# A change to a kernel

A Trainium2 kernel in raw Bass. Each change is traced through the code before it is run; then its result is given, and at the end why.

## The inputs

From the reference program:

~~~python
D_MODEL = 1024
BATCH = 1
SEQ = 512
DEPTH = 1
GRID_W = 64
CTX_LEN = 256
N_MIXERS = 4
D_FF = 4 * D_MODEL
N_MOD = 6
EPS = 1e-6
CONV_W = 3
HG_HEAD_DIM = 128
HG_HEADS = D_MODEL // HG_HEAD_DIM
HG_CHUNK = 32
S5_GROUP = 16
S5_GROUPS = D_MODEL // S5_GROUP
S5_STATE = 64
S5_DT_MIN = 1e-3
S5_DT_MAX = 1e-1
NA_HEADS = 16
NA_HEAD_DIM = D_MODEL // NA_HEADS
NA_ROWS = 8
NA_COLS = 16
NA_STRIP = 2 * NA_COLS
DEPTH_2 = 2
N_ATTN_HEADS = 8
HEAD_DIM = D_MODEL // 16
ATTN_DIM = N_ATTN_HEADS * HEAD_DIM
Q_BLOCK = 128
FORGET_BIAS_MEAN = 3.0
POOL_WINDOWS = (2, 4, 8, 16)
N_POOL_GROUPS = len(POOL_WINDOWS)
POOL_GROUP_DIM = D_MODEL // 8
POOL_DIM = N_POOL_GROUPS * POOL_GROUP_DIM
EVEN_IN_DIM = 3 * ATTN_DIM + N_ATTN_HEADS + POOL_DIM
EVEN_MIX_DIM = ATTN_DIM + POOL_DIM
CONV_DIM = D_MODEL
CONV_WIDTH = 31
D_FF_2 = 2816
FFN_CONV_WIDTH = 3
N_EVEN = (DEPTH_2 + 1) // 2
N_ODD = DEPTH_2 // 2
_drawn_inputs = setup_inputs
def setup_inputs(seed=0):
    out = dict(first_inputs(seed))
    for name, value in second_inputs(seed + 1).items():
        if name != "x":
            out[name + "_2"] = value
    return out
def setup_inputs(seed=0):
    import zlib
    import numpy as np
    out = dict(_drawn_inputs(seed))
    spreads = {}
    factors = {'norm_gains': 3.136,
     'even_q_norm_g_2': 6.268,
     'even_k_norm_g_2': 4.957,
     'odd_dw_b_2': 3.386,
     'odd_ln_b_2': 6.951,
     'ffn_conv_b_2': 3.341,
     'odd_norm_g_2': 3.405,
     'odd_ln_g_2': 3.218}
    for name, (base, spread) in spreads.items():
        noise = np.random.default_rng([zlib.crc32(name.encode()), seed]).standard_normal(out[name].shape)
        drawn = base * np.exp(spread * noise) if base else spread * noise
        out[name] = jnp.asarray(drawn.astype(out[name].dtype))
    for name, factor in factors.items():
        out[name] = (out[name] * factor).astype(out[name].dtype)
    return out
~~~

## The kernel

This version passes the check below. Parts that the changes do not touch are left out, as marked.

~~~python
from contextlib import ExitStack
import concourse.bass as bass
from concourse import mybir
F32 = mybir.dt.float32
F32R = mybir.dt.float32r
ALU = mybir.AluOpType
ACT = mybir.ActivationFunctionType
AX = mybir.AxisListType
ds = bass.ds
P = 128
T = 512
TB = T // P
D = 1024
DC = D // P
F1 = 4 * D
F2 = 2816
NG = F2 // P
HEADS, DH = 8, 64
WINDOWS = (2, 4, 8, 16)
# ... lines 20 to 29 stand in the diff
LN_EXP, SILU, SIGMOID = "natural_log_exp_and_others", "silu_and_others", "sigmoid_and_others"
U_SCIN, U_SCOUT, U_MLP = 0, 12, 16
U_EVEN = U_MLP + 32
U_EOUT = U_EVEN + 8
U_PW1 = U_EOUT + 4 + 34
U_PW2 = U_PW1 + 8
U_FFN = (U_EOUT + 4, U_PW2 + 4)
U_END = U_FFN[1] + 34
GROUPS = ((0, 4, 8), (4, 4, 8), (8, 3, 6))
ROWS, TILE_ROWS = {}, []
for _names in ([("ada_b", 48), ("gains", 32), ("sc_conv", 24), ("c", 8)],
               [("even_norm", 8), ("odd_norm", 8), ("dw_b", 8), ("ln_g", 8), ("ln_b", 8),
# ... lines 42 to 51 left out
TILE_COL = [sum(TILE_ROWS[:t]) for t in range(VT)]
# ... lines 53 to 56 left out
def summed(a):
    return (a // 2 + 1, (a + 1) // 2) if a < 8 else (a - 3, 4)
def window_mods(u):
# ... lines 60 to 68 stand in the diff
        base = (nc.sbuf_base + 63) // 64 * 64
        def at(name, kib, shape, dt=F32):
            return nc.alloc_sbuf_tensor_at(name, shape, dt, offset=base + int(kib * 1024))
        def sem(name):
            return ctx.enter_context(nc.semaphore(name))
        X = at("X", 0, [P, DC, T])
        XH = at("XH", 16, [P, DC, T], F32R)
        XL = at("XL", 32, [P, DC, T], F32R)
        OT = at("OT", 16, [P, TB, T])
        PS = at("PS", 24, [P, 4, T])
        HH = at("HH", 48, [P, 8, T], F32R)
        HL = at("HL", 64, [P, 8, T], F32R)
        VROW = at("VROW", 48, [P, VT, P])
        CR = at("CR", 48, [97, HEADS, T])
        UP = at("UP", 64, [P, 4, 16 + T])
        PA = at("PA", 72.5, [P, 2, 16 + T])
        RAW = at("RAW", 80, [P, 2, 8, UW])
        WH = at("WH", 96, [P, 2, 8, UW], F32R)
        WL = at("WL", 112, [P, 2, 8, UW], F32R)
        Y = at("Y", 128, [P, DC, T])
        XROW = at("XROW", 128, [P, TB, D])
        QK = at("QK", 128, [P, 8, T])
        UPAD = at("UPAD", 128, [P, DC, PADU + T])
        VCOL = at("VCOL", 145, [P, sum(TILE_ROWS)])
        MACC = at("MACC", 148.5, [P, 6 * D])
        SQT = at("SQT", 148.5, [P, 8, T])
        V = at("V", 164.5, [P, TB, T])
        CV = at("CV", 148.5, [P, DC, T])
        ARAW = at("ARAW", 172.5, [P, 2, 8, UW])
        FRAW = at("FRAW", 172.5, [P, 8, P])
# ... lines 99 to 106 stand in the diff
        PR = at("PR", 180.5, [P, 2, T])
        PT = at("PT", 188.5, [P, 2, T])
        TA = at("TA", 188.5, [P, 2, T])
        TF = at("TF", 192.5, [P, 2, T])
        CA = at("CA", 188.5, [8, 2, 256 + T])
        ZP = at("ZP", 196.5, [P, 2, 2 + T])
        R = at("R", 200.75, [P, T])
        SQ = at("SQ", 202.75, [P, T])
        IDENT = at("IDENT", 204.75, [P, P])
        ONES = at("ONES", 205.25, [P, P])
        BD = at("BD", 205.75, [P, P])
        MASK = at("MASK", 206.25, [P, P])
        small = at("small", 206.75, [P, 136])
# ... lines 120 to 125 stand in the diff
                VCOL[:, TILE_COL[t] + r + k:TILE_COL[t] + r + k + n]
        def sc_(k, n=1):
            return small[:, k:k + n]
        s_raw = [sem("unit_loaded_even"), sem("unit_loaded_odd")]
        s_gate = [sem("gate_columns_loaded_even"), sem("gate_columns_loaded_odd")]
        s_hi, s_lo = sem("half_unit_hi"), sem("half_unit_lo")
        s_mm, s_ev = sem("unit_multiplied"), sem("unit_banks_emptied")
        s_x, s_h = sem("input_chunk_ready"), sem("hidden_chunk_ready")
        s_xin = sem("x_rows_loaded")
        s_vin0, s_vin, s_vin2 = sem("first_vectors_loaded"), sem("vectors_loaded"), sem("bf_loaded")
        s_const, s_const0 = sem("constants_ready"), sem("constants_cleared")
        s_xt, s_xe, s_vt, s_ve = sem("x_turned"), sem("x_copied"), sem("vectors_turned"), sem("vectors_copied")
        s_cs, s_sm = sem("silu_c"), sem("small_vector_step")
# ... lines 139 to 142 left out
        s_ss, s_ln, s_r = sem("channel_sum"), sem("ln_of_sum"), sem("rms_ready")
        sp_t, sp_y, sp_h = sem("split_scaled"), sem("split_shifted"), sem("split_hi")
        s_pn = sem("postnorm_scaled")
        c_z, c_t, c_y, c_g, c_h = (sem("gconv_" + x) for x in ("cv", "centre", "taps", "gated", "hi"))
        m_r, m_f, m_h = (sem("mlp_" + x) for x in ("relu", "squared", "hi"))
        f_z, f_t, f_y, f_s, f_p, f_h = (sem("ffn_" + x) for x in ("z", "centre", "taps", "silu", "product", "hi"))
        s_fw, s_fh, s_fl, s_f = sem("forget_w"), sem("forget_w_hi"), sem("forget_w_lo"), sem("forget_logits")
        e_f, e_a, e_c, e_cr = sem("logit_biased"), sem("logit_act"), sem("cumsum_step"), sem("decay_rows")
        e_q, e_sq, s_hn, e_ln, e_r = (sem("qk_" + x) for x in ("chunk", "squared", "head_sum", "ln", "rms"))
        e_u, e_w = sem("pool_input"), sem("window_step")
        s_wp, e_mx, s_pm, e_ph = sem("pool_w"), sem("pool_mixed"), sem("pool_product"), sem("pool_hi")
        a_qk, a_row = sem("head_qk"), sem("head_decay_rows")
        a_s, a_min, a_e, a_rr = (sem("attn_" + x) for x in ("scores", "min", "exp", "recip"))
# ... lines 156 to 172 stand in the diff
        @block.sync
        def _(sp):
            def load(u, j, w, c0, k0=0, kn=8):
                if not (isinstance(u, int) and u < 2):
                    sp.wait_ge(s_lo, u * 2 - 2)
                sp.dma_start(RAW[:, j, 0:kn, :], w[:, k0:k0 + kn, ds(c0, UW)]).then_inc(s_raw[j], 16)
            def load_mod(a):
                if a in (3, 5, 7, 9):
                    sp.wait_ge(s_ap, summed(a - 2)[1])
                elif a >= 2:
                    sp.wait_ge(s_ad, summed(a - 2)[0])
                sp.dma_start(ARAW[:, a % 2], ada[:, :, a * UW:a * UW + UW]).then_inc(s_ar[a % 2], 16)
# ... lines 185 to 260 left out
            def feed_forward(layer):
                up, down = wview("ffn_w_up_2", layer), wview("ffn_w_down_2", layer)
                u = U_FFN[layer]
                for first, steps, kn in GROUPS:
# ... lines 265 to 267 left out
                    u += 2 * steps
                    with sp.Fori(0, 2) as it:
                        for j in range(2):
                            load(it * 2 + (u + j), j, down, it * (2 * UW) + j * UW, 2 * first, kn)
# ... lines 272 to 275 left out
            for n in range(DC):
                sp.wait_ge(s_lo, (U_PW1 + n) * 2 - 2)
                sp.dma_start(RAW[:, n % 2, :, 0:P], pw1[:, :, 0, n * P:n * P + P]).then_inc(s_raw[n % 2], 16)
                sp.dma_start(RAW[:, n % 2, :, P:UW], pw1[:, :, 1, n * P:n * P + P]).then_inc(s_gate[n % 2], 16)
            with sp.Fori(0, 2) as it:
# ... lines 281 to 291 stand in the diff
                pool.memset(m[:, :], v).then_inc(s_const0, 1)
            pool.memset(sc_(S_EPS), EPS).then_inc(s_const, 1)
            pool.wait_ge(s_const0, 4)
            pool.affine_select(out=IDENT[:, :], in_=IDENT[:, :], compare_op=ALU.not_equal, fill=1.0, base=0,
                               pattern=[[-1, P]], channel_multiplier=1).then_inc(s_const, 1)
            pool.affine_select(out=MASK[:, :], in_=MASK[:, :], compare_op=ALU.is_ge, fill=MASKED, base=0,
# ... lines 298 to 310 left out
            for g, w in enumerate(WINDOWS):
                src, have = UP[:, g, :], 1
                while have < w:
                    last = 2 * have == w
                    lo = 16 if last else 2 * have - 1
                    dst = PS[:, g, :] if last else PA[:, step % 2, lo:]
                    if step:
                        pool.wait_ge(e_w, step)
                    pool.tensor_tensor(dst, src[:, lo:], src[:, lo - have:16 + T - have], ALU.add).then_inc(e_w, 1)
                    src, have, step = PA[:, step % 2, :], 2 * have, step + 1
            for g, w in enumerate(WINDOWS):
                for t in range(w - 1):
                    pool.wait_ge(e_w, step)
                    pool.tensor_scalar(PS[:, g, t:t + 1], PS[:, g, t:t + 1], float(w) / (t + 1), 0.0,
                                       ALU.mult, ALU.add).then_inc(e_w, 1)
# ... lines 326 to 346 stand in the diff
                if half == 0:
                    if not (isinstance(u, int) and u < 2):
                        act.wait_ge(s_mm, u - 1)
                    act.wait_ge(s_raw[j], (u - j) * 8 + 16)
                    if isinstance(u, int) and U_PW1 <= u < U_PW2:
                        act.wait_ge(s_gate[j], (u - U_PW1 - j) * 8 + 16)
                a, b = (0, 4) if half == 0 else (4, kn)
                act.activation(WH[:, j, a:b, :], RAW[:, j, a:b, :], ACT.Copy).then_inc(s_hi, 1)
# ... lines 355 to 357 left out
            def square(stat, m, src):
# ... lines 359 to 480 left out
            with act.Fori(0, HEADS // 2) as pair:
# ... lines 482 to 486 left out
                for s in range(10):
# ... lines 488 to 494 left out
                    if s >= 2:
# ... lines 496 to 499 left out
                        act.activation(PT[:, k % 2, 0:n], PS_[:, 4 + k % 2, 0:n], ACT.Copy).then_inc(a_tc, 1)
            for c in range(4):
                act.wait_ge(a_ot, 16)
                act.activation(XH[:, c, :], PS_[:, c, :], ACT.Copy).then_inc(a_h, 1)
            for g in range(4):
                act.wait_ge(s_pm, g + 1)
                act.activation(XH[:, 4 + g, :], PS_[:, 4 + g, :], ACT.Copy, scale=col("pool_scale", g)).then_inc(e_ph, 1)
            for u in range(U_EOUT, U_EOUT + 4):
                if u < U_EOUT + 3:
                    hi_half(u + 2, u % 2, 0)
                    hi_half(u + 2, u % 2, 1)
                for c in range(2):
# ... lines 512 to 517 stand in the diff
                act.preload_act_table_set(SILU)
                for first, steps, kn in GROUPS:
                    with act.Fori(0, steps) as it:
                        for j, half in ((0, 0), (1, NG)):
                            hi_half(it * 2 + (u + 2 + j), j, 0)
                            for c in range(2):
                                z = it * 4 + (t0 + 4 * first + 2 * j + c + 1)
                                act.wait_ge(f_z, z)
                                if j == 1:
                                    act.wait_ge(f_s, it * 2 + (t0 // 2 + 2 * first + c + 1))
                                act.activation(TA[:, c, :], ZP[:, c, 2:T + 2], ACT.Identity,
                                               scale=col(f"fw{layer}2", it * 2 + (half + 2 * first + c)),
                                               bias=col(f"fb{layer}", it * 2 + (half + 2 * first + c))).then_inc(f_t, 1)
                            hi_half(it * 2 + (u + 2 + j), j, 1)
                            for c in range(2):
                                if j == 0:
                                    act.wait_ge(f_y, it * 8 + (2 * t0 + 8 * first + 3 + c))
                                    act.activation(TF[:, c, :], TA[:, c, :], ACT.Silu).then_inc(f_s, 1)
                                else:
                                    act.wait_ge(f_p, it * 2 + (t0 // 2 + 2 * first + c + 1))
                                    act.activation(HH[:, ds(it * 2 + c, 1), :], TF[:, c:c + 1, :], ACT.Copy).then_inc(f_h, 1)
                    u += 2 * steps
                    last = first + steps == 11
                    if not last:
                        with act.Fori(0, 2) as it:
                            for j in range(2):
                                hi_half(it * 2 + (u + 2 + j), j, 0)
                                hi_half(it * 2 + (u + 2 + j), j, 1)
# ... lines 546 to 551 stand in the diff
                                hi_half(v + 2, v % 2, 1)
                            if next_stat is not None:
                                for c in range(2):
                                    n = 2 * (v - u) + c
                                    square(next_stat, n, X[:, n, :])
                    u += 4
            split(3, "ffn_norm", 0)
            prep_late(U_FFN[0] + 1)
            feed_forward(0, ST_X3)
# ... lines 561 to 577 stand in the diff
                j = n % 2
                act.wait_ge(s_mm, U_PW1 + n + 1)
                if n >= 2:
                    act.wait_ge(g_u, n - 1)
# ... lines 582 to 609 stand in the diff
            act.activation(R[:, :], R[:, :], ACT.Exp, scale=-0.5).then_inc(n_r, 1)
            act.preload_act_table_set(SILU)
            for c in range(DC):
                act.wait_ge(n_t, c + 1)
                if c >= 2:
                    act.wait_ge(s_x, 48 + c - 1)
                act.activation(TF[:, c % 2, :], CV[:, c, :] if c else CP[:, 0, :], ACT.Silu, scale=col("ln_g", c),
                               bias=col("ln_b", c)).then_inc(n_a, 1)
                act.wait_ge(n_a, c + 1)
                act.activation(XH[:, c, :], TF[:, c % 2, :], ACT.Copy).then_inc(n_h, 1)
            act.preload_act_table_set(LN_EXP)
            for u in range(U_PW2, U_PW2 + 4):
                if u < U_PW2 + 3:
                    hi_half(u + 2, u % 2, 0)
                    hi_half(u + 2, u % 2, 1)
                for c in range(2):
                    n = 2 * (u - U_PW2) + c
                    square(ST_F1, n, X[:, n, :])
            rms(ST_F1, 1.0 / D)
# ... lines 629 to 637 stand in the diff
            def lo_half(u, j, half, kn=8):
                dve.wait_ge(s_hi, u * 2 + (half + 1))
                a, b = (0, 4) if half == 0 else (4, kn)
                tt(WL[:, j, a:b, :], RAW[:, j, a:b, :], WH[:, j, a:b, :].bitcast(F32), ALU.subtract).then_inc(s_lo, 1)
# ... lines 642 to 644 left out
            def clear_sum(stat):
                dve.memset(SQ[:, :], 0.0).then_inc(s_sqa, 1)
            def add_square(stat, m):
                dve.wait_ge(s_sqr, 8 * stat + m + 1)
                dve.wait_ge(s_sqa, 9 * stat + 1 + m)
                tt(SQ[:, :], SQ[:, :], TF[:, m % 2, :], ALU.add).then_inc(s_sqa, 1)
            def banks(j, c):
                return PS_[:, 2 * j + c, :]
            def mod_unit(a):
                dve.wait_ge(s_ar[a % 2], 16 * (a // 2 + 1))
                dst = MACC[:, a * UW:a * UW + UW]
# ... lines 656 to 662 left out
            def split(m, gs=None, gain=None, k=0):
                dve.wait_ge(s_r, (ST_X0, ST_X1, ST_X2, ST_F0, ST_X3, ST_F1)[m] + 1)
                def scaled(c):
# ... lines 666 to 693 left out
            def residual_window(u, j, n, stat=None, dst=X, first=False, prep=True):
                dve.wait_ge(s_mm, u + 1)
                for c in range(2):
                    d = dst[:, ds(n + c, 1), :] if not isinstance(n, int) else dst[:, n + c:n + c + 1, :]
                    src = PS_[:, 2 * j + c:2 * j + c + 1, :]
# ... lines 699 to 862 left out
            with dve.Fori(0, HEADS // 2) as pair:
                for h in range(2):
                    lo, hi = h * DH, h * DH + DH
# ... lines 866 to 896 left out
            def feed_forward(layer, next_stat):
# ... lines 898 to 900 left out
                for first, steps, kn in GROUPS:
                    with dve.Fori(0, steps) as it:
                        for j, half in ((0, 0), (1, NG)):
# ... lines 904 to 928 left out
                            if j == 1:
                                for c in range(2):
                                    n = it * 2 + c
                                    dve.wait_ge(f_h, it * 2 + (t0 // 2 + 2 * first + c + 1))
                                    tt(HL[:, ds(n, 1), :], TF[:, c:c + 1, :], HH[:, ds(n, 1), :].bitcast(F32),
                                       ALU.subtract).then_inc(s_h, 1)
                    u += 2 * steps
                    if first + steps < 11:
                        with dve.Fori(0, 2) as it:
                            for j in range(2):
                                residual_window(it * 2 + (u + j), j, it * 4 + 2 * j)
# ... lines 940 to 946 stand in the diff
            prep_late(U_FFN[0] + 1)
            feed_forward(0, ST_X3)
            split(4, gain="odd_norm")
            prep_late(U_PW1 + 1)
            dve.memset(UPAD[:, :, 0:PADU], 0.0).then_inc(s_zero, 1)
            def pw1_window(n):
                j = n % 2
                dve.wait_ge(s_mm, U_PW1 + n + 1)
                dve.wait_ge(g_s, n + 1)
                tt(UPAD[:, n, PADU:], PS_[:, 2 * j, :], TF[:, j, :], ALU.mult).then_inc(g_u, 1)
                dve.wait_ge(g_u, n + 1)
# ... lines 958 to 1016 stand in the diff
                    normed(c + 2)
            clear_sum(ST_F1)
            for u in range(U_PW2, U_PW2 + 4):
                residual_window(u, u % 2, 2 * (u - U_PW2), ST_F1)
# ... lines 1021 to 1029 stand in the diff
                if not (isinstance(u, int) and u < 2):
                    pe.wait_ge(s_ev, u - 1)
                for k in range(kn):
                    if k == 0 or k == 4:
                        pe.wait_ge(s_lo, u * 2 + (k // 4 + 1))
                    pe.wait_ge(ready, base_ + k + 1)
                    for c in range(2):
                        wh, wl = (w[:, j, k, c * P:c * P + P] for w in (WH, WL))
                        o = PS_[:, 2 * j + c, :]
                        pe.matmul(o, wh, mh[:, k, :], start=(k == 0), stop=False)
                        pe.matmul(o, wh, ml[:, k, :], start=False, stop=False)
                        mm = pe.matmul(o, wl, mh[:, k, :], start=False, stop=(k == kn - 1))
                mm.then_inc(s_mm, 1)
            def x_units(u0, n, base_):
                with pe.Fori(0, n // 2) as it:
                    for j in range(2):
                        product(it * 2 + (u0 + j), j, XH, XL, 8, s_x, base_)
            def h_units(u0, n, base_, kn=8):
                with pe.Fori(0, n // 2) as it:
                    for j in range(2):
                        product(it * 2 + (u0 + j), j, HH, HL, kn, s_h, base_)
            def channel_sum(stat):
# ... lines 1052 to 1055 left out
            def mod_product(a):
                pe.wait_ge(s_ar[a % 2], 16 * (a // 2 + 1))
                pe.wait_ge(s_cs, 1)
                for n in range(2):
                    for k in range(8):
                        mm = pe.matmul(PS_[:, COL_BANK, 2 * a + n:2 * a + n + 1], ARAW[:, a % 2, k, n * P:n * P + P],
# ... lines 1062 to 1065 left out
            for t in range(VT):
# ... lines 1067 to 1072 left out
                if t == 0:
                    pe.wait_ge(s_xin, 16)
                    for c in range(DC):
                        if c >= 4:
                            pe.wait_ge(s_xe, c - 3)
                        for b in range(TB):
                            tr = pe.transpose(PS_[:, c % 4, b * P:b * P + P], XROW[:, b, c * P:c * P + P], IDENT[:, :])
# ... lines 1080 to 1085 left out
            for n in (0, 1, 4, 5, 8, 9, 12, 13):
                mm = pe.matmul(PS_[:, COL_BANK, n:n + 1], MACC[:, n * P:n * P + P], ONES[:, 0:1], start=True, stop=True)
# ... lines 1088 to 1091 left out
            for u in range(12, 16):
                if u == 14:
                    pe.wait_ge(s_ad, 20)
                    pe.wait_ge(s_sm, 1)
                    for n in range(16, 48):
                        mm = pe.matmul(PS_[:, COL_BANK, n:n + 1], MACC[:, n * P:n * P + P], ONES[:, 0:1], start=True,
# ... lines 1098 to 1109 left out
            for k in range(8):
# ... lines 1111 to 1114 left out
                mm = pe.matmul(o, FL[:, k, :], XH[:, k, :], start=False, stop=(k == 7))
# ... lines 1116 to 1123 left out
            for j in range(2):
# ... lines 1125 to 1127 left out
                for b in range(TB):
                    o = PS_[:, 2 * j + b // 2, b % 2 * UW:b % 2 * UW + UW]
                    for k in range(8):
                        xh, xl = (x[:, k, b * P:b * P + P] for x in (XH, XL))
                        pe.matmul(o, xh, WH[:, j, k, :], start=(k == 0), stop=False)
                        pe.matmul(o, xl, WH[:, j, k, :], start=False, stop=False)
                        mm = pe.matmul(o, xh, WL[:, j, k, :], start=False, stop=(k == 7))
# ... lines 1135 to 1142 left out
            with pe.Fori(0, HEADS // 2) as pair:
                for s in range(11):
                    if s < 8:
# ... lines 1146 to 1150 left out
                        bank = PS_[:, S_BANKS[s % 4], :]
# ... lines 1152 to 1154 left out
                    if 2 <= s < 10:
# ... lines 1156 to 1159 left out
                        for b in range(k % 4 + 1):
                            tr = pe.transpose(PS_[:, 4 + k % 2, b * P:b * P + P], PR[:, k % 2, b * P:b * P + P], IDENT[:, :])
                        tr.then_inc(a_t, 1)
                    if s >= 3:
# ... lines 1164 to 1167 left out
                        for b in range(k % 4 + 1):
                            mm = pe.matmul(PS_[:, k % 2, 0:DH], PT[:, k % 2, b * P:b * P + P],
# ... lines 1170 to 1172 left out
            for c in range(4):
                for b in range(TB):
                    pe.transpose(PS_[:, c, b * P:b * P + P], OT[:, b, c * P:c * P + P], IDENT[:, :]).then_inc(a_ot, 1)
# ... lines 1176 to 1179 left out
            pe.wait_ge(s_x, 28)
            x_units(U_EOUT, 4, 24)
            channel_sum(ST_F0)
            def feed_forward(layer):
# ... lines 1184 to 1242 stand in the diff
        "odd_ln_g_2", "odd_ln_b_2", "odd_w_pw2_2", "ffn_norm_g_2", "ffn_w_up_2", "ffn_conv_w_2",
        "ffn_conv_b_2", "ffn_w_down_2"]
def kernel(**inputs):
# ... lines 1246 to 1258 left out
~~~

## The check

Each version is built for the chip and then run in the instruction-level simulator with its race detector on. The run must end, and the outputs must be finite and agree with the reference within bounds. A version can fail by a data race, a semaphore race, a deadlock, NaN or inf, wrong values, a read of memory that it has not written, or a refusal by the build. The simulator fills memory that was never written with NaN and refuses most reads of bytes that still belong to an earlier tile.

## Change 1, to the kernel above

~~~diff
--- before.py
+++ after.py
@@ -20,10 +20,11 @@
 WINDOW_STEPS = sum(w.bit_length() - 1 + w - 1 for w in WINDOWS)
 TAPS = 31
 PADU = TAPS - 1
-TAPS_PE = (3, 3, 3, 3, 3, 3, 6, 12)
+TAPS_PE = (0, 3, 4, 4, 4, 5, 8, 12)
 TAPS_ADD = (10, 10, 10, 10, 10, 10, 10, 9)
 TAPS_DVE = tuple(TAPS - a - b for a, b in zip(TAPS_PE, TAPS_ADD))
-RING = 8
+RING = 6
+POOL_SUMS = 4
 EPS = 1e-6
 UW = 256
 MASKED = 1e30
@@ -60,9 +61,9 @@
     first = 8 + u + (u + 2) // 3
     return range(first, first + (2 if u % 3 == 0 else 1))
 def scaled_tap(n, k):
-    return sum(TAPS_ADD[:n]) + n + k
+    return sum(TAPS_ADD[:n]) + k
 def added_tap(n, k):
-    return scaled_tap(n, k) - n - (1 if k >= 0 else 0)
+    return scaled_tap(n, k) - n - 1
 def program(nc, i, out):
     ctx = ExitStack()
     with ctx:
@@ -99,8 +100,10 @@
         FH = at("FH", 176.5, [P, 8, P], F32R)
         FL = at("FL", 180.5, [P, 8, P], F32R)
         DG = at("DG", 172.5, [P, 2, max(TAPS_PE), P])
+        PIVOT = at("PIVOT", 186.5, [P, T])
         CP = at("CP", 48, [P, 8, T])
         PRD = at("PRD", 64, [P, RING, T])
+        SQS = at("SQS", 76, [P, T])
         WP = at("WP", 184.5, [P, 4, P])
         QS = at("QS", 172.5, [97, 2, T])
         KS = at("KS", 176.5, [97, 2, T])
@@ -120,6 +123,8 @@
         PS_ = ctx.enter_context(nc.psum_tensor("PSUM", [P, 8, T], F32))
         ST_BANK, COL_BANK = 4, 5
         S_BANKS = (2, 3, 6, 7)
+        TURN_BANKS, LAST_BANKS = (6, 7, 4, 5), (2, 3, 6, 7)
+        TAP_BANKS, SUM_BANK, SQUARE_BANK = ((4, 5), (6, 7)), 0, 1
         def col(name, k=0, n=1):
             t, r = ROWS[name]
             return VCOL[:, ds(k + (TILE_COL[t] + r), n)] if not isinstance(k, int) else \
@@ -156,17 +161,17 @@
         a_t, a_tc, a_o, a_oe = (sem("attn_" + x) for x in ("turned", "copied", "out", "out_copied"))
         a_ot, a_h = sem("attn_out_turned"), sem("attn_out_hi")
         g_s, g_u, g_v, g_o, g_d, g_m = (sem("conf_" + x) for x in
-                                        ("sigmoid", "input", "tap", "odd_taps_added", "diagonals", "taps_pe"))
-        g_p, g_a, g_x, g_z, g_n, g_k = (sem("conf_" + x) for x in
-                                        ("scaled_taps", "scaled_taps_added", "chunk", "first_chunk_centred",
-                                         "first_chunk_mean", "minus_mean_weights"))
-        n_q, n_s, n_1 = (sem("ln_" + x) for x in ("square", "sums", "last_sum"))
-        n_d, n_v, n_l, n_r = (sem("ln_" + x) for x in ("mean", "variance", "ln", "rsqrt"))
-        n_c, n_p, n_t, n_a, n_h = (sem("ln_" + x) for x in
-                                   ("centred", "centred_by_pool", "scaled", "silu", "hi"))
+                                        ("sigmoid", "input", "tap", "scaled_sum_added", "diagonals", "taps_pe"))
+        g_p, g_a, g_x, g_z, g_n, g_c, g_k = (sem("conf_" + x) for x in
+                                             ("scaled_taps", "scaled_taps_added", "chunk", "first_chunks_centred",
+                                              "first_mean", "first_mean_copied", "minus_mean_weights"))
+        n_q, n_s, n_p, n_b, n_1 = (sem("ln_" + x) for x in
+                                   ("square", "sums_pe", "sums_pool", "squares_pool", "channel_sum"))
+        n_d, n_v, n_l, n_r = (sem("ln_" + x) for x in ("mean_squared", "variance", "ln", "rsqrt"))
+        n_c, n_t, n_a, n_h = (sem("ln_" + x) for x in ("centred", "scaled", "silu", "hi"))
         s_zero = sem("pads_cleared")
         s_yt, s_out = sem("out_turned"), sem("out_stored")
-        s_yc = [sem("out_copied_left"), sem("out_copied_right")]
+        s_yc, s_yr, s_ya = sem("turned_columns_copied"), sem("last_rows_multiplied"), sem("last_rows_added")
         block = ctx.enter_context(nc.Block())
         def wview(name, layer=0):
             return i[name][layer].rearrange("(k p) n -> p k n", p=P)
@@ -281,11 +286,14 @@
                 for j in range(2):
                     load(it * 2 + (U_PW2 + j), j, pw2, it * (2 * UW) + j * UW)
             feed_forward(1)
+            rows_out = out[0].rearrange("(b p) d -> p b d", p=P)
+            for n in range(3):
+                sp.wait_ge(s_yc, 2 * n + 4)
+                sp.dma_start(rows_out[:, :, n * UW:n * UW + UW], XROW[:, :, n * UW:n * UW + UW]).then_inc(s_out, 16)
             for b in range(TB):
-                sp.wait_ge(s_yc[0], b + 1)
-                sp.wait_ge(s_yc[1], b + 1)
-                sp.dma_start(out[0, b * P:b * P + P, :], XROW[:, b, :]).then_inc(s_out, 16)
-            sp.wait_ge(s_out, 16 * TB)
+                sp.wait_ge(s_ya, b + 1)
+                sp.dma_start(out[0, b * P:b * P + P, 3 * UW:D], XROW[:, b, 3 * UW:D]).then_inc(s_out, 16)
+            sp.wait_ge(s_out, 16 * (3 + TB))
         @block.gpsimd
         def _(pool):
             for m, v in ((IDENT, 0.0), (ONES, 1.0), (BD, 0.0), (MASK, 0.0)):
@@ -326,21 +334,37 @@
                     step += 1
             pool.wait_ge(a_s, 8 * (HEADS // 2))
             pool.memset(MASK[:, :], -1.0 / P).then_inc(g_k, 1)
-            for n in range(DC):
-                if n:
-                    at_ = added_tap(n, -1)
-                    pool.wait_ge(g_p, scaled_tap(n, -1) + 1)
-                    pool.wait_ge(g_a, at_)
-                    pool.tensor_tensor(CP[:, n - 1, :], CP[:, n - 1, :], PRD[:, at_ % RING, :], ALU.add).then_inc(g_a, 1)
+            def add_scaled(n):
                 for k in range(1, TAPS_ADD[n]):
-                    at_ = added_tap(n, k)
+                    before = added_tap(n, k)
                     pool.wait_ge(g_p, scaled_tap(n, k) + 1)
-                    if at_:
-                        pool.wait_ge(g_a, at_)
-                    pool.tensor_tensor(CP[:, n, :], CP[:, n, :], PRD[:, at_ % RING, :], ALU.add).then_inc(g_a, 1)
-            pool.wait_ge(n_d, 2)
-            for c in range(2, DC):
-                pool.tensor_tensor(CV[:, c, :], CV[:, c, :], SQ[:, :], ALU.subtract).then_inc(n_p, 1)
+                    if before:
+                        pool.wait_ge(g_a, before)
+                    pool.tensor_tensor(CP[:, n, :], CP[:, n, :], PRD[:, before % RING, :], ALU.add).then_inc(g_a, 1)
+            def add_sums(n):
+                pool.wait_ge(g_x, n + 1)
+                pool.wait_ge(n_p, n - 1)
+                pool.tensor_tensor(SQ[:, :], SQ[:, :], CV[:, n, :], ALU.add).then_inc(n_p, 1)
+                pool.wait_ge(n_q, n + 1)
+                pool.wait_ge(n_b, n - 1)
+                pool.tensor_tensor(SQS[:, :], SQS[:, :], TA[:, n % 2, :], ALU.add).then_inc(n_b, 1)
+            for n in range(4):
+                add_scaled(n)
+            pool.wait_ge(g_x, 2)
+            pool.wait_ge(g_c, 1)
+            pool.tensor_tensor(CP[:, 0, :], CV[:, 0, :], PIVOT[:, :], ALU.add).then_inc(g_z, 1)
+            pool.tensor_tensor(CV[:, 1, :], CV[:, 1, :], PIVOT[:, :], ALU.add).then_inc(g_z, 1)
+            add_scaled(4)
+            pool.wait_ge(g_z, 2)
+            pool.tensor_tensor(SQ[:, :], CP[:, 0, :], CV[:, 1, :], ALU.add).then_inc(n_p, 1)
+            pool.wait_ge(n_q, 2)
+            pool.tensor_tensor(SQS[:, :], TA[:, 0, :], TA[:, 1, :], ALU.add).then_inc(n_b, 1)
+            add_scaled(5)
+            add_sums(2)
+            add_sums(3)
+            add_scaled(6)
+            add_sums(4)
+            add_scaled(7)
         @block.scalar
         def _(act):
             def hi_half(u, j, half, kn=8):
@@ -512,6 +536,12 @@
                     n = 2 * (u - U_EOUT) + c
                     square(ST_F0, n, X[:, n, :])
             rms(ST_F0, 1.0 / D)
+            def turned_copy(nth, n):
+                b = nth % 2 * 2
+                act.wait_ge(s_yt, nth + 1)
+                act.activation(XROW[:, b:b + 2, n * UW:n * UW + UW],
+                               PS_[:, TURN_BANKS[nth % 4], :].rearrange("p (b n) -> p b n", b=2), ACT.Copy
+                               ).then_inc(s_yc, 1)
             def feed_forward(layer, next_stat):
                 u = U_FFN[layer]
                 t0 = 4 * 11 * layer
@@ -546,6 +576,9 @@
                     else:
                         if next_stat is not None:
                             act.preload_act_table_set(LN_EXP)
+                        else:
+                            for half in range(2):
+                                turned_copy(half, 3)
                         for v in range(u, u + 4):
                             if v + 2 < U_END and not (next_stat is not None and v == u + 3):
                                 hi_half(v + 2, v % 2, 0)
@@ -561,17 +594,17 @@
             rms(ST_X3, 1.0 / D)
             split(4, "odd_norm", 0)
             prep_late(U_PW1 + 1)
-            def ring(at_):
-                if at_ >= RING:
-                    act.wait_ge(g_a, at_ - RING + 1)
-                return PRD[:, at_ % RING, :]
             def square_chunk(n):
-                if n:
+                if n < 2:
+                    act.wait_ge(g_z, n + 1)
+                else:
                     act.wait_ge(g_x, n + 1)
-                else:
-                    act.wait_ge(g_z, 1)
-                if n >= 2:
-                    act.wait_ge(n_s, n - 1)
+                    if n <= POOL_SUMS:
+                        act.wait_ge(n_b, n - 1 if n > 2 else 1)
+                    elif n == POOL_SUMS + 1:
+                        act.wait_ge(n_b, POOL_SUMS - 1)
+                    else:
+                        act.wait_ge(n_s, n - POOL_SUMS - 2)
                 act.activation(TA[:, n % 2, :], CV[:, n, :] if n else CP[:, 0, :], ACT.Square).then_inc(n_q, 1)
             act.preload_act_table_set(SIGMOID)
             for n in range(DC):
@@ -582,28 +615,34 @@
                 act.activation(TF[:, j, :], PS_[:, 2 * j + 1, :], ACT.Sigmoid).then_inc(g_s, 1)
                 hi_half(U_PW1 + n + 2, j, 0)
                 hi_half(U_PW1 + n + 2, j, 1)
-                if n >= 2:
-                    act.wait_ge(g_m, n - 1)
+                if n >= 3:
+                    act.wait_ge(g_m, n - 2)
                 for k in range(TAPS_PE[n]):
                     act.activation(DG[:, j, k, :], IDENT[:, :], ACT.Copy,
                                    scale=col("dw_w0", 8 * (TAPS - TAPS_PE[n] + k) + n)).then_inc(g_d, 1)
-                if n:
-                    act.wait_ge(g_m, n)
-                    act.activation(ring(added_tap(n, -1)), PS_[:, 7 - j, :], ACT.Copy).then_inc(g_p, 1)
+                if n == 2:
+                    act.wait_ge(g_n, 1)
+                    act.activation(PIVOT[:, :], PS_[:, TAP_BANKS[0][0], :], ACT.Copy).then_inc(g_c, 1)
                 act.wait_ge(g_u, n + 1)
                 for k in range(TAPS_ADD[n]):
-                    tap = TAPS_DVE[n] + k
-                    dst = ring(added_tap(n, k)) if k else CP[:, n, :]
-                    act.activation(dst, UPAD[:, n, tap:tap + T], ACT.Copy, scale=col("dw_w0", 8 * tap + n)
-                                   ).then_inc(g_p, 1)
-                if n >= 2:
-                    square_chunk(n - 2)
+                    tap, before = TAPS_DVE[n] + k, added_tap(n, k)
+                    if k and before >= RING:
+                        act.wait_ge(g_a, before - RING + 1)
+                    act.activation(PRD[:, before % RING, :] if k else CP[:, n, :], UPAD[:, n, tap:tap + T], ACT.Copy,
+                                   scale=col("dw_w0", 8 * tap + n)).then_inc(g_p, 1)
+                if n == 4:
+                    square_chunk(0)
+                    square_chunk(1)
+                elif n == 5:
+                    square_chunk(2)
+                    square_chunk(3)
+                elif n == 6:
+                    square_chunk(4)
             act.preload_act_table_set(LN_EXP)
-            square_chunk(DC - 2)
-            square_chunk(DC - 1)
+            for n in range(5, DC):
+                square_chunk(n)
             act.wait_ge(n_1, 1)
-            act.activation(TF[:, 0, :], PS_[:, ST_BANK, :], ACT.Square, scale=1.0 / D).then_inc(n_d, 1)
-            act.activation(SQ[:, :], PS_[:, ST_BANK, :], ACT.Copy, scale=1.0 / D).then_inc(n_d, 1)
+            act.activation(TF[:, 0, :], PS_[:, SUM_BANK, :], ACT.Square, scale=1.0 / D).then_inc(n_d, 1)
             act.wait_ge(n_v, 1)
             act.activation(R[:, :], R[:, :], ACT.Ln, bias=sc_(S_EPS)).then_inc(n_l, 1)
             act.wait_ge(n_l, 1)
@@ -629,9 +668,9 @@
             split(5, "ffn_norm", 8)
             prep_late(U_FFN[1] + 1)
             feed_forward(1, None)
-            for b in range(TB):
-                act.wait_ge(s_yt, 2 * b + 2)
-                act.activation(XROW[:, b, T:D], PS_[:, (2 * b + 1) % 4, :], ACT.Copy).then_inc(s_yc[1], 1)
+            for n in range(3):
+                for half in range(2):
+                    turned_copy(2 * n + 2 + half, n)
         @block.vector
         def _(dve):
             tt, stt = dve.tensor_tensor, dve.scalar_tensor_tensor
@@ -940,7 +979,7 @@
                     else:
                         if next_stat is not None:
                             clear_sum(next_stat)
-                        for v in range(u, u + 4):
+                        for v in range(u, u + (4 if next_stat is not None else 3)):
                             residual_window(v, v % 2, 2 * (v - u), next_stat, prep=v + 2 < U_END)
                     u += 4
             split(3, gain="ffn_norm")
@@ -958,59 +997,55 @@
                 dve.tensor_copy(sc_(S_DUMP), sc_(S_EPS)).then_inc(s_ev, 1)
                 lo_half(U_PW1 + n + 2, j, 0)
                 lo_half(U_PW1 + n + 2, j, 1)
-            def taps(n, first, last):
-                done = sum(TAPS_DVE[:n])
-                for tap in range(first, last):
+            def taps(n):
+                done, single = sum(TAPS_DVE[:n]), n == DC - 1
+                a, b = (PS_[:, bank, :] for bank in TAP_BANKS[n % 2])
+                for tap in range(TAPS_DVE[n]):
                     src, w = UPAD[:, n, tap:tap + T], col("dw_w0", 8 * tap + n)
                     if tap == 0:
-                        dve.tensor_scalar(CV[:, n, :], src, w, col("dw_b", n), ALU.mult, ALU.add).then_inc(g_v, 1)
-                    elif tap == 1:
-                        dve.tensor_scalar(R[:, :], src, w, None, ALU.mult).then_inc(g_v, 1)
-                    else:
+                        dve.tensor_scalar(b, src, w, col("dw_b", n), ALU.mult, ALU.add).then_inc(g_v, 1)
+                        continue
+                    if tap == 1 and n == 0:
+                        dve.tensor_scalar(a, src, w, None, ALU.mult).then_inc(g_v, 1)
+                        continue
+                    if tap == 1 and not single:
+                        dve.wait_ge(g_m, n)
+                    if single:
+                        dve.wait_ge(g_v, done + tap)
+                    elif tap >= 2:
                         dve.wait_ge(g_v, done + (tap - 1))
-                        acc = R[:, :] if tap % 2 else CV[:, n, :]
-                        stt(acc, src, w, acc, ALU.mult, ALU.add).then_inc(g_v, 1)
-            def odd_taps(n):
-                dve.wait_ge(g_v, sum(TAPS_DVE[:n + 1]))
-                tt(CV[:, n, :], CV[:, n, :], R[:, :], ALU.add).then_inc(g_o, 1)
-            def chunk(n):
+                    acc = a if tap % 2 and not single else b
+                    stt(acc, src, w, acc, ALU.mult, ALU.add).then_inc(g_v, 1)
+                dve.wait_ge(g_v, done + TAPS_DVE[n])
+                dve.wait_ge(g_a, added_tap(n, TAPS_ADD[n]))
+                tt(CP[:, n, :], b, CP[:, n, :], ALU.add).then_inc(g_o, 1)
                 dve.wait_ge(g_o, n + 1)
-                dve.wait_ge(g_a, added_tap(n + 1, -1) + 1)
-                tt(CV[:, n, :], CV[:, n, :], CP[:, n, :], ALU.add).then_inc(g_x, 1)
+                if single:
+                    dve.wait_ge(g_m, n)
+                tt(CV[:, n, :], a, CP[:, n, :], ALU.add).then_inc(g_x, 1)
+            dve.wait_ge(s_zero, 5)
             for n in range(DC):
-                if n == 0:
-                    dve.wait_ge(s_zero, 5)
                 pw1_window(n)
-                if n == 2:
-                    dve.wait_ge(g_n, 1)
-                    tt(CP[:, 0, :], CV[:, 0, :], PS_[:, COL_BANK, :], ALU.add).then_inc(g_z, 1)
-                taps(n, 0, 8)
-                if n:
-                    chunk(n - 1)
-                taps(n, 8, TAPS_DVE[n])
-                odd_taps(n)
-            last = DC - 1
-            dve.wait_ge(g_o, DC)
-            dve.wait_ge(g_a, added_tap(last, TAPS_ADD[last]))
-            tt(CV[:, last, :], CV[:, last, :], CP[:, last, :], ALU.add).then_inc(g_o, 1)
-            dve.wait_ge(g_o, DC + 1)
-            dve.wait_ge(g_m, DC)
-            tt(CV[:, last, :], CV[:, last, :], PS_[:, 7, :], ALU.add).then_inc(g_x, 1)
-            dve.wait_ge(n_s, DC)
+                taps(n)
+            dve.wait_ge(n_s, DC - POOL_SUMS - 1)
             dve.wait_ge(n_d, 1)
-            stt(R[:, :], PS_[:, COL_BANK, :], 1.0 / D, TF[:, 0, :], ALU.mult, ALU.subtract).then_inc(n_v, 1)
-            def chunk_(c):
+            stt(R[:, :], PS_[:, SQUARE_BANK, :], 1.0 / D, TF[:, 0, :], ALU.mult, ALU.subtract).then_inc(n_v, 1)
+            def chunk(c):
                 return CV[:, c, :] if c else CP[:, 0, :]
+            def centred(c):
+                stt(chunk(c), PS_[:, SUM_BANK, :], -1.0 / D, chunk(c), ALU.mult, ALU.add).then_inc(n_c, 1)
             def normed(c):
-                dve.wait_ge(*((n_c, c + 1) if c < 2 else (n_p, c - 1)))
-                tt(chunk_(c), chunk_(c), R[:, :], ALU.mult).then_inc(n_t, 1)
-            dve.wait_ge(n_d, 2)
-            for c in range(2):
-                tt(chunk_(c), chunk_(c), SQ[:, :], ALU.subtract).then_inc(n_c, 1)
+                dve.wait_ge(n_c, c + 1)
+                tt(chunk(c), chunk(c), R[:, :], ALU.mult).then_inc(n_t, 1)
+            centred(0)
+            centred(1)
+            centred(2)
             dve.wait_ge(n_r, 1)
             normed(0)
             normed(1)
             for c in range(DC):
+                if c + 3 < DC:
+                    centred(c + 3)
                 dve.wait_ge(n_h, c + 1)
                 tt(XL[:, c, :], TF[:, c % 2, :], XH[:, c, :].bitcast(F32), ALU.subtract).then_inc(s_x, 1)
                 if c + 2 < DC:
@@ -1021,9 +1056,10 @@
             split(5, gain="ffn_norm", k=8)
             prep_late(U_FFN[1] + 1)
             feed_forward(1, None)
+            dve.wait_ge(s_yc, 2)
             for b in range(TB):
-                dve.wait_ge(s_yt, 2 * b + 1)
-                dve.tensor_copy(XROW[:, b, 0:T], PS_[:, (2 * b) % 4, :]).then_inc(s_yc[0], 1)
+                dve.wait_ge(s_yr, b + 1)
+                tt(XROW[:, b, 3 * UW:D], PS_[:, LAST_BANKS[b], 0:UW], XROW[:, b, 3 * UW:D], ALU.add).then_inc(s_ya, 1)
         @block.tensor
         def _(pe):
             def product(u, j, mh, ml, kn=8, ready=None, base_=0):
@@ -1184,59 +1220,122 @@
                 u, h = U_FFN[layer], 40 + 22 * layer
                 for first, steps, kn in GROUPS:
                     x_units(u, 2 * steps, 32 if layer == 0 else 56)
-                    h_units(u + 2 * steps, 4, h + 2 * first, kn)
-                    u += 2 * steps + 4
+                    u += 2 * steps
+                    if layer == 0 or first + steps < 11:
+                        h_units(u, 4, h + 2 * first, kn)
+                    else:
+                        last_columns(u, h + 2 * first, kn)
+                    u += 4
+            def turned(nth, n):
+                for half in range(2):
+                    bank = TURN_BANKS[(nth + half) % 4]
+                    for b in range(2):
+                        for c in range(2):
+                            tr = pe.transpose(PS_[:, bank, b * UW + c * P:b * UW + c * P + P],
+                                              X[:, 2 * n + c, (2 * half + b) * P:(2 * half + b) * P + P], IDENT[:, :])
+                    tr.then_inc(s_yt, 1)
+            def last_columns(u, base_, kn):
+                pe.wait_ge(s_ev, u - 6)
+                turned(0, 3)
+                product(u, u % 2, HH, HL, kn, s_h, base_)
+                product(u + 1, (u + 1) % 2, HH, HL, kn, s_h, base_)
+                pe.wait_ge(s_ev, u + 1)
+                turned(2, 0)
+                product(u + 2, u % 2, HH, HL, kn, s_h, base_)
+                pe.wait_ge(s_ev, u + 2)
+                pe.wait_ge(s_yc, 2)
+                turned(4, 1)
+                j = (u + 3) % 2
+                pe.wait_ge(s_lo, (u + 3) * 2 + 2)
+                for b in range(TB):
+                    if b == 2:
+                        pe.wait_ge(s_ev, u + 3)
+                        pe.wait_ge(s_yc, 4)
+                        turned(6, 2)
+                    if b >= 2:
+                        pe.wait_ge(s_yc, b + 3)
+                    o = PS_[:, LAST_BANKS[b], 0:UW]
+                    for k in range(kn):
+                        xh, xl = (x[:, k, b * P:b * P + P] for x in (HH, HL))
+                        pe.matmul(o, xh, WH[:, j, k, :], start=(k == 0), stop=False)
+                        pe.matmul(o, xl, WH[:, j, k, :], start=False, stop=False)
+                        mm = pe.matmul(o, xh, WL[:, j, k, :], start=False, stop=(k == kn - 1))
+                    mm.then_inc(s_yr, 1)
             feed_forward(0)
             channel_sum(ST_X3)
             def taps(n):
                 first = sum(TAPS_PE[:n])
-                o = PS_[:, 6 + n % 2, :]
+                o = PS_[:, TAP_BANKS[n % 2][0], :]
                 pe.wait_ge(g_u, n + 1)
                 if n >= 2:
-                    pe.wait_ge(g_p, scaled_tap(n - 1, -1) + 1)
+                    pe.wait_ge(g_x, n - 1)
+                    pe.wait_ge(g_c, 1)
                 for k in range(TAPS_PE[n]):
                     pe.wait_ge(g_d, first + (k + 1))
                     tap = TAPS - TAPS_PE[n] + k
                     mm = pe.matmul(o, DG[:, n % 2, k, :], UPAD[:, n, tap:tap + T], start=(k == 0),
-                                   stop=(n == 0 and k == TAPS_PE[n] - 1))
-                if n:
-                    pe.wait_ge(g_x, 1)
+                                   stop=(n == 1 and k == TAPS_PE[n] - 1))
+                if n >= 2:
                     mm = pe.matmul(o, MASK[:, :], CV[:, 0, :], start=False, stop=True)
                 mm.then_inc(g_m, 1)
-            def sums(n):
-                pe.wait_ge(*((g_x, n + 1) if n else (g_z, 1)))
-                mm = pe.matmul(PS_[:, ST_BANK, :], ONES[:, :], CV[:, n, :] if n else CP[:, 0, :], start=(n == 0),
-                               stop=(n == DC - 1))
+            def unit_with_taps(n):
+                u, j = U_PW1 + n, n % 2
+                pe.wait_ge(s_ev, u - 1)
+                for k in range(8):
+                    if k == 0 or k == 4:
+                        pe.wait_ge(s_lo, u * 2 + (k // 4 + 1))
+                    if k == 4 and n >= 2:
+                        taps(n - 1)
+                    pe.wait_ge(s_x, 40 + k + 1)
+                    for c in range(2):
+                        wh, wl = (w[:, j, k, c * P:c * P + P] for w in (WH, WL))
+                        o = PS_[:, 2 * j + c, :]
+                        pe.matmul(o, wh, XH[:, k, :], start=(k == 0), stop=False)
+                        pe.matmul(o, wh, XL[:, k, :], start=False, stop=False)
+                        mm = pe.matmul(o, wl, XH[:, k, :], start=False, stop=(k == 7))
+                mm.then_inc(s_mm, 1)
+            pe.wait_ge(g_k, 1)
+            for n in range(DC):
+                unit_with_taps(n)
+                if n == 2:
+                    pe.wait_ge(g_x, 1)
+                    pe.matmul(PS_[:, TAP_BANKS[0][0], :], MASK[:, :], CV[:, 0, :], start=True, stop=True
+                              ).then_inc(g_n, 1)
+            taps(DC - 1)
+            pe.wait_ge(s_ev, U_PW1 + DC - 1)
+            pe.wait_ge(n_p, POOL_SUMS)
+            pe.matmul(PS_[:, SUM_BANK, :], ONES[:, :], SQ[:, :], start=True, stop=False)
+            pe.wait_ge(n_b, POOL_SUMS)
+            pe.matmul(PS_[:, SQUARE_BANK, :], ONES[:, :], SQS[:, :], start=True, stop=False)
+            for n in range(POOL_SUMS + 1, DC):
+                pe.wait_ge(g_x, n + 1)
+                mm = pe.matmul(PS_[:, SUM_BANK, :], ONES[:, :], CV[:, n, :], start=False, stop=(n == DC - 1))
                 if n == DC - 1:
                     mm.then_inc(n_1, 1)
                 pe.wait_ge(n_q, n + 1)
-                mm = pe.matmul(PS_[:, COL_BANK, :], ONES[:, :], TA[:, n % 2, :], start=(n == 0), stop=(n == DC - 1))
-                mm.then_inc(n_s, 1)
-            pe.wait_ge(g_k, 1)
-            for n in range(DC):
-                product(U_PW1 + n, n % 2, XH, XL, 8, s_x, 40)
-                if n:
-                    taps(n - 1)
-                if n == 2:
-                    pe.wait_ge(g_x, 1)
-                    pe.matmul(PS_[:, COL_BANK, :], MASK[:, :], CV[:, 0, :], start=True, stop=True).then_inc(g_n, 1)
-                if n >= 3:
-                    sums(n - 3)
-            sums(DC - 3)
-            taps(DC - 1)
-            sums(DC - 2)
-            sums(DC - 1)
-            x_units(U_PW2, 4, 48)
+                pe.matmul(PS_[:, SQUARE_BANK, :], ONES[:, :], TA[:, n % 2, :], start=False, stop=(n == DC - 1)
+                          ).then_inc(n_s, 1)
+            def two_units(u, base_):
+                pe.wait_ge(s_ev, u)
+                for j in range(2):
+                    pe.wait_ge(s_lo, (u + j) * 2 + 2)
+                for first, last, units in ((0, 5, (0, 1)), (5, 8, (0,)), (5, 8, (1,))):
+                    for k in range(first, last):
+                        pe.wait_ge(s_x, base_ + k + 1)
+                        for j in units:
+                            for c in range(2):
+                                wh, wl = (w[:, j, k, c * P:c * P + P] for w in (WH, WL))
+                                o = PS_[:, 2 * j + c, :]
+                                pe.matmul(o, wh, XH[:, k, :], start=(k == 0), stop=False)
+                                pe.matmul(o, wh, XL[:, k, :], start=False, stop=False)
+                                mm = pe.matmul(o, wl, XH[:, k, :], start=False, stop=(k == 7))
+                    if last == 8:
+                        mm.then_inc(s_mm, 1)
+            two_units(U_PW2, 48)
+            for j in range(2):
+                product(U_PW2 + 2 + j, j, XH, XL, 8, s_x, 48)
             channel_sum(ST_F1)
             feed_forward(1)
-            pe.wait_ge(s_ev, U_END)
-            for n in range(2 * TB):
-                if n >= 4:
-                    pe.wait_ge(s_yc[n % 2], n // 2 - 1)
-                for c in range(4):
-                    tr = pe.transpose(PS_[:, n % 4, c * P:c * P + P], X[:, n % 2 * 4 + c, n // 2 * P:n // 2 * P + P],
-                                      IDENT[:, :])
-                tr.then_inc(s_yt, 1)
 _INS = ["x", "c", "ada_w", "ada_b", "norm_gains", "mlp_w_in", "mlp_w_out", "sc_w_in", "sc_conv", "sc_w_out",
         "even_norm_g_2", "even_w_in_2", "even_b_f_2", "even_q_norm_g_2", "even_k_norm_g_2", "even_w_pool_2",
         "even_pool_scale_2", "even_w_out_2", "odd_norm_g_2", "odd_w_pw1_2", "odd_dw_w_2", "odd_dw_b_2",
~~~

### Trace

**Step 1. The hunks.**
- Constants: TAPS_PE becomes (0,3,4,4,4,5,8,12), so TAPS_DVE is (21,18,17,17,17,16,13,10). RING is 6 and POOL_SUMS is 4.
- scaled_tap and added_tap lose the odd per-chunk entry.
- Buffers: PIVOT at 186.5 and SQS at 76. Banks: TURN_BANKS, LAST_BANKS, TAP_BANKS ((4,5),(6,7)), SUM_BANK 0, SQUARE_BANK 1.
- Semaphores: g_c, n_b, s_yr and s_ya are new, n_p gets a new meaning, and s_yc becomes single.
- sync: stores by column block, then the last columns by row block.
- gpsimd: add_scaled, centring of chunks 0 and 1, sums in SQ and SQS.
- scalar: turned_copy, new waits in square_chunk, PIVOT copy, squares at n = 4, 5, 6.
- vector: taps accumulate in PSUM, centred reads SUM_BANK, and the final add goes into XROW.
- tensor: last_columns, taps inside the unit, sums in banks 0 and 1, two_units.

**Step 2. Space.** DG has 2*12*512 bytes = 12 KiB, from 172.5 to 184.5. WP ends at 186.5, PIVOT ends at 188.5, and TA begins there. PRD ends at 64 + 12 = 76, SQS ends at 78, and RAW begins at 80. Nothing live at the same time overlaps.

**Step 3. Counts of the scaled taps.** Does the ring index match its producers? For n=0, k=1, added_tap is 1-0-1 = 0; for n=1, k=1 it is 11-2 = 9, after nine adds of chunk 0. For n=7, k=8 it is 78-8 = 70. g_p rises once per k, so `scaled_tap(n, k) + 1` is exact. The scalar engine's wait `before - RING + 1` frees slot before-6. DVE waits for `added_tap(n, TAPS_ADD[n])`: 9 for chunk 0 and 71 for chunk 7. Index and producer agree.

**Step 4. Tap banks.** Chunk 0 starts both banks on DVE: tap 0 in bank 5, tap 1 in bank 4. For chunk 1, PE writes bank 6 in unit 2 at k=4 and raises g_m to 1; DVE waits `g_m, n` = 1 before tap 1. Chunk 2 uses bank 4 again: PE waits g_x 1 and g_c 1, after the pivot copy. Chunk 7 keeps all its DVE taps in bank 7 and waits g_m 7 before it reads bank 6. Each `stt` has one PSUM tensor input and writes fp32, which the Trainium skill's PSUM page allows. This part holds.

**Step 5. Can unit and tap waits close a circle?** Unit 2 at k=4 waits g_u 2. DVE reaches window 1 after taps(0), which needs only chunk 0's scaled taps and nine adds. Unit 3 waits g_u 3, from window 2, which follows DVE taps(1) and needs g_m 1 from unit 2. Scalar at n=2 waits g_n 1, which PE gives after unit 2 and g_x 1. Unit 7 repeats the pattern with taps(6). Every wait points backwards.

**Step 6. Sums and TA slots.** gpsimd raises n_p and n_b to 1 at the start and to 4 after add_sums(4). Square 3 waits n_b 2, square 4 waits n_b 3, and square 5 waits n_b 3 for TA slot 1. Square 6 writes TA slot 0, which add_sums(4) reads, but its wait is `n_s, n - POOL_SUMS - 2` = 0, which is empty. Is it ordered otherwise? Before it, the scalar engine waited for g_a 70-6+1 = 65 in chunk 7. Chunk 6 ends at 63, so adds 63 and 64, issued after add_sums(4), have completed. Each Q7 core goes through its instructions in turn and an instruction completes on all eight, so the read has ended. The order is indirect but present. Square 7 waits n_s 1, which covers PE's read of slot 1.

**Step 7. Sum matmuls.** PE waits `s_ev, U_PW1 + DC - 1`, so window 6 has left banks 0 and 1. SQ holds chunks 0 to 4, and matmuls add 5, 6 and 7. n_1 rises at the last sum and n_s reaches 3, which DVE awaits. The scalar engine reads bank 0 for the mean squared, raises n_d, and only then does DVE read bank 0.

**Step 8. How long does bank 0 stay in use?** `centred(c)` reads `PS_[:, SUM_BANK, :]`, bank 0, for each of the eight chunks. DVE's order is centred 0, 1, 2, then normed 0 and 1, then the loop:
- c=0: centred(3), wait n_h 1, XL[0] with s_x 49.
- c=1: centred(4), wait n_h 2, s_x 50.
- c=2: centred(5). c=3: centred(6). c=4: centred(7), then s_x 53.

So when s_x becomes 49, centred(4) to centred(7) have still to read bank 0. The old code had copied the mean to SQ (`act.activation(SQ[:, :], PS_[:, ST_BANK, :]...)`), in a bank the following units did not use. Both that copy and the bank choice are gone.

**Step 9. Who writes bank 0 next?** PE goes on to `two_units(U_PW2, 48)`. Its waits are:
- `s_ev, u` with u = U_PW2 = U_PW1+8. Window 7 gives the eighth increment, long past.
- `s_lo` (U_PW2)*2+2 and (U_PW2+1)*2+2. Windows 6 and 7 made these halves through lo_half(U_PW1+n+2).
- `s_x, base_ + k + 1` = 49 for k=0.

Then j=0, c=0 gives `o = PS_[:, 2 * j + c, :]` = bank 0, with start=True. PE waits on neither n_c nor n_t, and s_x 49 follows only centred(3).

Is there an indirect order? s_x 50 follows centred(4), 51 follows centred(5), and 53 follows centred(7), but the k=0 matmuls need only 49. DVE itself runs centred(4) without waiting for anything from PE. The two streams are unordered in both directions: centred(4) may read the bank while PE writes it, and centred(5) to centred(7) wait for later n_h values and come later still, so they are likely to see partial products of unit U_PW2 in place of the channel sum. The PSUM page also names a PE write and a VectorE read on one bank and quadrant as a collision when they coincide.

**Step 10. Bank 1.** The variance `stt` reads SQUARE_BANK before n_v, and R and everything up to n_h 1 hang on that, so s_x 49 covers it. Only bank 0 is exposed.

**Step 11. The end of the kernel.** turned(0,3) fills banks 6 and 7, turned(2,0) fills 4 and 5, turned(4,1) takes 6 and 7 after s_yc 2, and turned(6,2) takes 4 and 5 after s_yc 4. The last rows use banks 2 and 3 after s_ev u+2, and 6 and 7 after s_yc 5 and 6. DVE adds into XROW after s_yc 2 and s_yr, and the store waits s_ya. Increments total eight for s_yc and four each for s_yr and s_ya. No circle appears. XROW shares bytes with Y and UPAD; the readers of UPAD finished before the second feed-forward part.

**Step 12. Weighing.** No deadlock or refused operand appears before the normalization. The fault met first is the bank 0 overlap: `two_units` writes it on s_x 49, while centred(4) and later chunks still read SUM_BANK. No semaphore orders them on any schedule, so the race detector should report it. Wrong values would follow too, but only as a consequence. The forecast is a data race on PSUM bank 0.

Verdict before the run: it fails with a data race (chance of passing: 4 in 100).

### Result

The version failed with a data race.

~~~text
PsumBankConflict: PSUM bank conflict (core 0): PE WRITE(PSUM) and the earlier DVE READ(PSUM) both use PSUM bank 0, partitions 0-31, and nothing orders them: the earlier instruction is DVE instruction #1333 and engine PE is only synchronized with DVE instructions through #1331.
Prior Instruction I-6699 : DVE TensorScalarPtr out=[dt.float32@CV_71_set+2048:[[4096, 128], [1, 512]]] in=[dt.float32@PSUM_set:[[4096, 128], [1, 512]], -0.0009765625, dt.float32@CV_71_set+2048:[[4096, 128], [1, 512]]] op0=AluOpType.mult reverse0=False op1=AluOpType.add reverse1=False apply_transpose=False is_tensor_scalar_addr=False is_scalar_tensor_tensor=True is_tensor_tensor_scan=False negate_second_output=False  update:S[ln_centred]++1
Current Instruction I-12106 :  PE Matmult wait:S[input_chunk_ready]>=49 out=[dt.float32@PSUM_set:[[4096, 128], [1, 512]]] in=[dt.float32r@XH_50_set:[[4096, 128], [1, 512]], dt.float32r@WH_61_set:[[4096, 128], [1, 128]]] start_tensor_calc=True stop_tensor_calc=False tile_size=(128, 128) tile_position=(0, 0) 
~~~

## Trying a fix

Steps 8 and 9 found this. DVE #1333 is `centred(4)` (offset 2048 elements), #1331 the `XL[0]` write behind `s_x` 49, #1332 `normed(2)`. PE's k=0 matmul, I-12106, needs `n_c` at `DC`, when every read of `SUM_BANK` has completed. Waiting keeps the uncopied mean.

~~~diff
--- before.py
+++ after.py
@@ -1332,4 +1332,5 @@
                     if last == 8:
                         mm.then_inc(s_mm, 1)
+            pe.wait_ge(n_c, DC)
             two_units(U_PW2, 48)
             for j in range(2):
~~~

Only `centred` raises `n_c`, once per chunk, so 8 covers all its bank 0 reads. `centred(7)` runs at c=4 after `n_h` 4, which rests on DVE and the scalar engine and on no product of `U_PW2`; the new wait closes no circle. No space or bank changes. The remaining risk is a second fault in `last_columns` or the output stores, which this run had not reached. Their printed counts agree, so a pass is likely. Chance of passing: 88 in 100.

The patched version passed the check.

The run confirms that a wait for `n_c` 8 closes the bank 0 race and that no second fault shows under the check; the patched version was not run on a chip. The patch cures the fault. It gives up the overlap of the k=0 to k=3 matmuls of `two_units` with `centred(4)` to `centred(7)`. Another place to mend is the centring code, by reading the mean from a copy in SBUF, as before the change.

## Why change 1 failed

The rule is that a PSUM bank and quadrant passes to its next writer only after every other engine's last read of it. The change breaks it: `s_x` 49 admits PE to bank 0 while `centred(4)` to `centred(7)` have still to read it. The Trainium skill's PSUM page says that a PE write and a VectorE read on one bank and quadrant at once is a hardware collision. Before the change, the copy of the mean in `SQ`, awaited through `n_d` 2, and a sum in bank 4 protected these lines. On a chip, accesses that coincide would raise `PSUM_COLLISION`, and the read could return wrong data.

The trace in hindsight. Steps 8 and 9 decided it, and they hold. Step 8's list leaves out the normed calls of the loop, which changes no order it uses. Step 11 leans partly on left-out lines of the feed-forward part.

To carry over. When a copy out of PSUM is dropped and later instructions read the bank directly, list every remaining read and compare the last with the semaphore value that admits the bank's next writer. If the result moves to another bank, check that bank's previous reader too.
